# A change to a kernel

A Trainium2 kernel in raw Bass. Each change is traced through the code before it is run; then its result is given, and at the end why.

## The inputs

From the reference program:

~~~python
D_MODEL = 1024
BATCH = 1
SEQ = 512
DEPTH = 2
GRID_W = 64
CTX_LEN = 256
MIX_WIDTH = D_MODEL
F_GROUPS = 4
F_CH = MIX_WIDTH // 2 // F_GROUPS
F_WIDTH = F_GROUPS * F_CH
H_DIFF = 4
DH = MIX_WIDTH // 2 // H_DIFF // 2
DV = 2 * DH
QK_WIDTH = H_DIFF * 2 * DH
ATT_WIDTH = H_DIFF * DV
F0 = 0
Q0 = F0 + F_WIDTH
K0 = Q0 + QK_WIDTH
V0 = K0 + QK_WIDTH
G0 = V0 + ATT_WIDTH
EVEN_IN = G0 + MIX_WIDTH
CONV_WIDTH = MIX_WIDTH
CONV_K = 3
ODD_IN = 4 * CONV_WIDTH
N_EVEN = (DEPTH + 1) // 2
N_ODD = DEPTH // 2
ROPE_BASE = 10000.0
Q_BLOCK = 128
EPS = 1e-6
ATTN_SCALE = DH ** -0.5
HEAD_DIM = 64
A_HEADS = 8
A_KV = 2
B_HEADS = 8
B_KV = 2
C_HEADS = 16
D_FF = 2816
WINDOW = 128
NA_KH = 8
NA_KW = 16
ROPE_THETA = 10000.0
EVEN_IN_2 = (A_HEADS + 2 * A_KV + B_HEADS + 2 * B_KV) * HEAD_DIM
EVEN_OUT = (A_HEADS + B_HEADS) * HEAD_DIM
ODD_IN_2 = 3 * C_HEADS * HEAD_DIM
ODD_OUT = C_HEADS * HEAD_DIM
NEG_INF = -1e30
_drawn_inputs = setup_inputs
def setup_inputs(seed=0):
    out = dict(first_inputs(seed))
    for name, value in second_inputs(seed + 1).items():
        if name != "x":
            out[name + "_2"] = value
    return out
def setup_inputs(seed=0):
    import zlib
    import numpy as np
    out = dict(_drawn_inputs(seed))
    spreads = {}
    factors = {'even_q_norm': 8.0,
     'even_k_norm': 8.0,
     'even_lambda_q1': 8.0,
     'even_subln': 6.927,
     'mix_norm_2': 2.692,
     'a_q_norm_2': 8.0,
     'a_k_norm_2': 8.0,
     'b_sink_2': 64.0,
     'c_rel_bias_2': 7.107}
    for name, (base, spread) in spreads.items():
        noise = np.random.default_rng([zlib.crc32(name.encode()), seed]).standard_normal(out[name].shape)
        drawn = base * np.exp(spread * noise) if base else spread * noise
        out[name] = __import__('jax').numpy.asarray(drawn.astype(out[name].dtype))
    for name, factor in factors.items():
        out[name] = (out[name] * factor).astype(out[name].dtype)
    return out
~~~

## The kernel

This version passes the check below. Parts that the changes do not touch are left out, as marked.

~~~python
import math
from contextlib import ExitStack
import concourse.bass as bass
from concourse import mybir
import numpy as np
P = 128
F32 = mybir.dt.float32
F32R = mybir.dt.float32r
ALU = mybir.AluOpType
ACT = mybir.ActivationFunctionType
AX = mybir.AxisListType
D = 1024
# ... lines 13 to 19 left out
NA_KW = 16
# ... lines 21 to 41 left out
assert all(n % RAW == 0 for _, n in SEGMENTS)
# ... lines 43 to 51 left out
CALLS = []
# ... lines 53 to 68 left out
NEAR = ((0, DH), (DH, P), (3 * DH, P), (5 * DH, DH))
NEAR_CHUNKS = (slice(0, 4, 3), slice(0, 2), slice(1, 3), slice(2, 4))
NEAR_VALUES = [[(0, 0, 2), (3, 0, 1), (1, 1, 2)], [(2, 2, 4), (1, 2, 3), (3, 3, 4)]]
def blocks(ap, first, step):
    block = ap[:, first:first + P]
# ... lines 74 to 84 left out
def build(nc, wstream, vecs, lams, xt, ctxt, cmat, rope, dft, wmask, nmask, nbias, out):
    with ExitStack() as ctx:
# ... lines 87 to 104 left out
        pb = ctx.enter_context(nc.psum_tensor("pb", [P, 8, 512], F32))
        ident, ones, bones, by_pairs, by_partners = (mat[:, i, :] for i in range(5))
        sq = [nb[:, 0, :], nb[:, 1, :]]
        acc, sd, rstd = nb[:, 2, :], nb[:, 3, :], nb[:, 4, :]
        HALF = TOK // 2
        def area(off, a, b):
            return ar[:, off:off + a * b].rearrange("p (a b) -> p a b", a=a)
        def flat(ap):
            return ap.rearrange("p a b -> p (a b)")
        def vcol(name, i=0):
            return vec[:, VEC[name] + i:VEC[name] + i + 1]
        HA = [area(0, KT, KEYS), area(KT * KEYS, KT, KEYS)]
        DFTN = [[area(14336 + 4096 * m + 2048 * s, 4, HALF) for s in range(2)] for m in range(2)]
        FAB = [[area(22528 + 2048 * b + 1024 * s, 4, 256) for s in range(2)] for b in range(2)]
        FU = [[area(26624 + 1024 * b + 512 * s, 1, TOK)[:, 0, :] for s in range(2)] for b in range(2)]
        DFTC = [area(28672 + 256 * s, 1, 256)[:, 0, :] for s in range(2)]
        KA = [area(14336 + 3072 * s, 4, KEYS) for s in range(2)]
        QA = [area(20480 + 2048 * s, 4, TOK) for s in range(2)]
        VA = [area(24576 + 3072 * s, 6, TOK) for s in range(2)]
        PTA = [[area(3072 * b + 1536 * s, 6, 2 * P) for s in range(2)] for b in range(2)]
        YA = [area(6144 + 4096 * s, KT, TOK) for s in range(2)]
        H = [area(4096 * s, KT, TOK) for s in range(2)]
        A_FFN = [area(8192 + JT * TOK * s, JT, TOK) for s in range(2)]
        YO = [area(8192 + 4096 * s, KT, TOK) for s in range(2)]
        E_Q = [[area(8192 + 6144 * g + 2048 * s, 4, TOK) for s in range(2)] for g in range(2)]
        E_K = [[area(8192 + 6144 * g + 4096 + 512 * s, 1, TOK)[:, 0, :] for s in range(2)] for g in range(2)]
        E_VP = [[ar[:, o:o + 8 * P].rearrange("p (s k c) -> p s k c", s=2, k=4)
                 for o in (8192 + 6144 * g + 5120, 20480 + 1024 * g)] for g in range(2)]
        E_PT = [[area(4096 * b + 2048 * s, 4, TOK) for s in range(2)] for b in range(2)]
        Y2 = [area(22528 + 4096 * s, KT, TOK) for s in range(2)]
        O_V = ar[:, 8192:17408].rearrange("p (z k q c) -> p z k q c", z=18, k=4, q=2)
        O_Y = [[ar[:, 8192 + 1024 * hp + TOK * s:8192 + 1024 * hp + TOK * (s + 1)] for hp in range(KT)] for s in range(2)]
        O_QK = [[[area(2048 * b + 1024 * w + 512 * s, 1, TOK)[:, 0, :] for s in range(2)]
                 for w in range(2)] for b in range(2)]
        O_PT = [[area((4096, 25600)[side] + 2048 * s, 4, TOK) for s in range(2)] for side in range(2)]
        O_H = [area(17408 + 4096 * s, KT, TOK) for s in range(2)]
        O_P = [tb[:, :, :].rearrange("p a b -> p (a b)")[:, 3 * P * i:3 * P * (i + 1)] for i in range(10)]
        def bias_buffer(hp):
            if hp % 2:
                return nb[:, 0:2, :].rearrange("p a b -> p (a b)")[:, 0:6 * P]
            return rt[:, 2:4, :].rearrange("p a b -> p (a b)")[:, 2 * P:8 * P]
        def pbuf(u):
            return tb[:, 3 * (u % 2):3 * (u % 2) + 3, :].rearrange("p a b -> p (a b)")
        fold = tiny[:, 56:64]
        ADA_PAIRS = (0, 0, 2, 1, 1, 1, 1, 1, 1, 1, 1, 1, 1, 1, 1, 1, 1)
        V_ORDER = (3, 4, 2, 5, 0, 1)
        SUMS_AT = (9, 13, 17, 20)
        def sum0(u):
            return tiny[:, 32 + u:33 + u]
# ... lines 154 to 159 stand in the diff
        SINK = 3 * P
        def late(v):
            return 2 if v < 14 else 3
        def pair_late(w):
            return [v for v in (w - 3, w - 2) if 0 <= v < 32 and v + late(v) == w]
        def half_side(w):
            return [s for s in (w - 6, w - 5, w - 4)
                    if 0 <= s < 32 and s + 2 + late(s) + (s > 0 and s % 4 == 0) == w]
        V_BANKS = (2, 2)
        PASSES = ((0, 0), (0, 1), (1, 0))
        HI_FIRST = ((0, 0), (1, 0), (0, 1))
        W = (w_hi, w_lo)
        OWN_HOME = {}
        def weights(part, n, t=0):
            if isinstance(t, int) and t == 0 and n in OWN_HOME:
                return ar[:, OWN_HOME[n] + GW * part:OWN_HOME[n] + GW * (part + 1)]
            return W[part][:, n % SPLIT, :]
        OWN_HOME.update({SPL0["odd2_out"] + 2 + i: 17408 + 2 * GW * i for i in range(4)})
        OUT_BANKS = (0, 1, 4, 5, 0, 1, 2, 3)
        OWN_HOME.update({SPL0["even_out"] + 2 + i: 14336 + 2 * GW * i for i in range(5)})
        OWN_HOME.update({SPL0["odd_in"] + 2 + i: 24576 + 2 * GW * i for i in range(2)})
        OWN_HOME.update({SPL0["gate_in"] + 2 + i: 22528 + 2 * GW * i for i in range(2)})
        ROT_BANKS = (4, 7)
        VA_BANKS = (0, 1, 2, 4, 5, 3)
        GAINS = ("q_g", "k_g", "aq_g", "ak_g")
        def gain_of(name, partner=False):
            c = 64 + GAINS.index(name) + (4 if partner else 0)
            return tiny[:, c:c + 1]
        def axial(ap):
            return ap.rearrange("p (h c x) -> p h x c", c=2, x=32)
        def rotated(c):
            return pb[:, ROT_BANKS[calls_before(c, "rope") % 2], :]
        RING0 = COUNT["ada0"] // RAW
        ADA0 = [b.rearrange("p a b -> p (a b)") for b in (raw[:, 0:2, :], raw[:, 2:4, :], tb[:, 4:8, :], rt[:, :, :])]
        s_ada0 = [sem(f"ada0_loaded{p}") for p in range(4)]
        s_raw = [sem(f"raw_loaded{i}") for i in range(RAW)]
        s_apart = sem("first_output_group_loaded")
        APART = rt[:, 0:2, :].rearrange("p a b -> p (a b)")
        def ring_count(g):
            return 16 * (g // RAW + 1 - RING0) - (16 if g % RAW == 0 and g >= RAW0["even_out"] else 0)
        s_hi, s_half = sem("w_hi_split"), sem("w_hi_half_split")
        s_still = sem("still_zero")
        s_split, s_first = sem("w_split"), sem("w_first_half_split")
        s_group = sem("groups_multiplied")
        s_ada = sem("ada_groups_multiplied")
        s_ev = sem("banks_evacuated")
        s_ld = {n: sem("loaded_" + n) for n in ("vec", "mat", "x", "ctx", "rope", "rope2", "dft", "dftc", "x2", "wmask", "lams",
                                                 "nmask")}
# ... lines 208 to 234 left out
        at = {n: sem("attn_" + n) for n in ("s", "mx", "e", "r", "p0", "p", "t", "hi", "lo", "o", "ob", "osq", "oss",
                                            "oln", "ors", "y", "yhi", "ylo", "dg", "oad", "c")}
        bt = {n: sem("attn2_" + n) for n in ("s", "mx", "e", "sink", "r", "p", "t", "hi", "lo", "o", "yhi", "ylo")}
        ct = {n: sem("attn3_" + n) for n in ("s", "mx", "e", "p", "t", "hi", "lo", "o", "yhi", "y0", "ylo", "qk_hi", "bm", "r")}
# ... lines 239 to 241 left out
        ns = {n: sem(f"norm_{n}") for n in ("sq", "acc", "ss", "ln", "rs", "t", "hi", "lo")}
# ... lines 243 to 255 left out
        def norm0(norm, what):
            def of(k):
                if k == "n6x":
                    return KT if what in ("hi", "lo") else 0
# ... lines 260 to 278 left out
        def _(sp):
# ... lines 280 to 318 left out
        def _(pool):
            pool.memset(still[:, :], 0.0).then_inc(s_still, 1)
            pool.wait_ge(s_still, 1)
            def split(g, n, t=0, guard=True, pairs=False, after=None):
                j = n % RAW
                src, hi, lo = raw[:, j, :], weights(0, n, t), weights(1, n, t)
                if pairs:
                    src = axial(src)
                    hi, lo = (w.rearrange("p (h x c) -> p h x c", x=32, c=2) for w in (hi, lo))
# ... lines 328 to 331 left out
                pool.tensor_scalar(hi, src, 1.0, 1.0, ALU.mult, ALU.mult).then_inc(s_hi, 1)
                pool.wait_ge(s_hi, t * RAW + (n + 1))
                pool.tensor_tensor(lo, src, hi.bitcast(F32), ALU.subtract).then_inc(s_split, 1)
# ... lines 335 to 367 left out
            def sinks(w):
                if w >= 16 + 4:
                    pool.wait_ge(bt["e"], 2 * (w - 4) + 2)
                else:
                    pool.wait_ge(bt["t"], 2 * (w - 4) + 2)
                for side in range(2):
                    h = 4 * side + (w % 16) // 4
                    pool.tensor_tensor(tb[:, P_ROWS[w % 4][side], SINK:SINK + 1], vcol("sink", h), still[:, 1:2],
                                       ALU.add).then_inc(bt["sink"], 1)
            def bias_mask(w):
                hp, j = divmod(w, 4)
                first, step = NEAR[j]
# ... lines 380 to 383 left out
                for side in range(2):
                    pool.tensor_tensor(in_two(O_P[2 * (w % 5) + side][:, 0:2 * P]),
                                       in_two(masks[:, 2 * P * j:2 * P * (j + 1)]),
                                       blocks(bias_buffer(hp), 3 * P * side + first - P * (j - 1), step),
                                       ALU.subtract).then_inc(ct["bm"], 1)
            for seg, groups in SEGMENTS:
# ... lines 390 to 425 left out
                if seg == "even2_out":
                    split(g0, n0)
                    for w in range(32):
# ... lines 429 to 433 left out
                        pool.wait_ge(bt["r"], w + 1)
                        for side in range(2):
                            p = tb[:, P_ROWS[w % 4][side], (0 if w < 16 else SINK - n):(n if w < 16 else SINK)]
                            pool.tensor_scalar(p, p, tiny[:, 40 + 2 * (w % 4) + side:41 + 2 * (w % 4) + side], 1.0,
                                               ALU.mult, ALU.mult).then_inc(bt["p"], 1)
# ... lines 439 to 441 left out
                if seg == "odd2_qk":
# ... lines 443 to 447 left out
                    pool.wait_ge(ns["lo"], norm0("n6", "lo") + KT)
# ... lines 449 to 472 left out
        def _(pe):
# ... lines 474 to 478 left out
            def group(bank, n, rhs, ready=None, t=0, kn=KT, k0=0, first=True, last=True,
                      middle=None):
                arrived(n, t)
                for k in range(kn):
# ... lines 483 to 486 left out
                    for i, (a, b) in enumerate(PASSES):
                        mm = pe.matmul(pb[:, bank, :], weights(a, n, t)[:, k * P:(k + 1) * P], rhs(b, k0 + k),
                                       start=(first and k == 0 and i == 0),
                                       stop=(last and k == kn - 1 and i == 2))
                mm.then_inc(s_group, 1)
            def side_by_side(many, tile_no, n, rhs, norm, halves=False):
# ... lines 493 to 496 left out
                for k in range(KT // 2):
                    h_ready(norm, "hi")(k)
# ... lines 499 to 518 left out
            def sum_squares_late(norm, bank=7):
                pe.wait_ge(ns["acc"], norm0(norm, "acc") + KT - 1)
                pe.matmul(pb[:, bank, :], ones, acc, start=True, stop=False)
                pe.wait_ge(ns["sq"], norm0(norm, "sq") + KT)
                pe.matmul(pb[:, bank, :], ones, sq[(KT - 1) % 2], start=False, stop=True).then_inc(ns["ss"], 1)
            def sum_squares(norm, bank=7, n=TOK):
                pe.wait_ge(ns["acc"], norm0(norm, "acc") + KT)
                pe.matmul(pb[:, bank, 0:n], ones, acc[:, 0:n], start=True, stop=True).then_inc(ns["ss"], 1)
            def h_ready(norm, part="lo"):
# ... lines 528 to 557 left out
            def fold_rows(src, bank):
                for q in range(4):
                    mm = pe.matmul(pb[:, bank, 8 * q:8 * q + 8], src[:, q * P:(q + 1) * P], fold, start=True, stop=True)
# ... lines 561 to 605 left out
            def qk_extra(c):
                _, _, gain, _, roped, n = CALLS[c]
# ... lines 608 to 676 left out
            def scores_a(u):
                h, t = divmod(u, 4)
# ... lines 679 to 681 left out
                for i, (a, b) in enumerate(PASSES):
                    for n0, n1, bank in ((0, TOK, 4), (TOK, KEYS, 5)):
                        for m in range(2):
                            rows = slice(64 * m, 64 * m + 64)
                            mm = pe.matmul(pb[:, bank + 2 * m, 0:n1 - n0], QA[a][rows, h, t * P:(t + 1) * P],
# ... lines 687 to 689 left out
            def turn_a(u):
                pe.wait_ge(at["p"], u + 1)
                for half in range(2):
                    if u == 14 and half == 1:
                        even_out_part(0, 2, 3)
                    if u >= 1:
                        pe.wait_ge(at["lo"], 2 * (u - 1) + half + 1)
# ... lines 697 to 702 left out
            def values_a(p, part):
                h, t0 = p // 2, 2 * (p % 2) * P
                if part == 0:
                    pe.wait_ge(at["lo"], 4 * p + 4)
# ... lines 707 to 714 left out
            def out_sums_a(h):
                pe.wait_ge(at["oad"], h + 1)
                pe.wait_ge(at["lo"], min(8 * h + 15, 32))
# ... lines 718 to 793 left out
            def ffn(name):
# ... lines 795 to 803 left out
                with pe.Fori(0, 2) as t:
                    for m in range(4):
                        bank_free(t0 + 44 + m, t * 4)
                        for c in range(3):
                            pe.wait_ge(ft["alo"], JT * i + min(8 * c + 8, JT))
                            group(m, n0 + 44 + 3 * m + c, lambda b, k: A_FFN[b][:, k, :], None, t * 12,
                                  kn=min(8, JT - 8 * c), k0=8 * c, first=(c == 0), last=(c == 2))
                if FFN_NEXT[name] == "n8":
                    sum_squares_late(FFN_NEXT[name])
            ffn("ffn0")
            def even2_tile(m):
                bank_free(TILE0["even2"] + m)
                def extras():
                    if m == 1:
                        sum_squares("n3", 5)
                    if 1 <= m <= 10:
                        qk_extra(12 + m - 1)
                group(m % 4, SPL0["even2"] + m, lambda b, k: H[b][:, k, :], h_ready("n3") if m == 0 else None,
                      middle=extras)
            for m in range(11):
                even2_tile(m)
            def turn_v(i):
                pe.wait_ge(s_ev, TILE0["even2"] + 11 + i)
                if i == 1:
                    pe.wait_ge(s_vlo, 4)
                for t in range(4):
                    mm = pe.transpose(pb[:, V_BANKS[i], t * P:(t + 1) * P], tb[:, 6 + i, t * P:(t + 1) * P], ident)
                mm.then_inc(s_vt, 1)
            def pair_b(w):
                return w // 16, (w % 16) // 4, w % 4
            def scores_b(w):
                g, i, j = pair_b(w)
                if 2 <= w < 18:
                    pe.wait_ge(bt["e"], 2 * (w - 2) + 2)
                elif w >= 18:
                    pe.wait_ge(bt["mx"], w - 1)
                lo, hi = (0, 4) if g == 0 else (chunks_of(j)[0], chunks_of(j)[-1] + 1)
                for q, (a, b) in enumerate(PASSES):
                    for side in range(2):
                        rows = slice(64 * side, 64 * side + 64)
                        mm = pe.matmul(pb[:, S_BANKS[w % 2][side], 0:(hi - lo) * P],
                                       E_Q[g][a][rows, i, j * P:(j + 1) * P], E_K[g][b][rows, lo * P:hi * P],
                                       start=(q == 0), stop=(q == 2))
                        if q == 2:
                            mm.then_inc(bt["s"], 1)
            def turn_b(w):
                g, i, j = pair_b(w)
                for side in range(2):
# ... lines 852 to 862 stand in the diff
            BANDED = [[(1, 0, 2), (0, 0, 2), (2, 1, 2)], [(2, 2, 4), (3, 2, 4), (1, 2, 3)]]
            def values_b(half, side):
                head = half // 2
                g = head // 4
                pe.wait_ge(bt["lo"], 4 * half + 2 + side + 1)
                if side == 0 and half % 2 == 0 and head >= 1:
                    pe.wait_ge(bt["ylo"], head)
                pieces = (BANDED if g else GLOBAL)[half % 2]
                for c, (k, q0, q1) in enumerate(pieces):
                    for q, (a, b) in enumerate(PASSES):
                        mm = pe.matmul(pb[:, 2, q0 * P:q1 * P], E_VP[g][a][:, side, k, :],
                                       E_PT[side][b][:, k, q0 * P:q1 * P],
                                       start=(side == 0 and c == 0 and q == 0),
                                       stop=(side == 1 and c == len(pieces) - 1 and q == 2))
                if side == 1:
                    mm.then_inc(bt["o"], 1)
            pe.wait_ge(s_ev, TILE0["even2"] + 10)
            pe.wait_ge(s_qlo, 17)
            def out_piece(m, k0, k1):
                arrived(SPL0["even2_out"] + m)
                for k in range(k0, k1):
                    pe.wait_ge(bt["ylo"], k + 1)
                    for i, (a, b) in enumerate(PASSES):
                        mm = pe.matmul(pb[:, m, :], weights(a, SPL0["even2_out"] + m)[:, k * P:(k + 1) * P],
                                       Y2[b][:, k, :], start=(k == 0 and i == 0), stop=(k == KT - 1 and i == 2))
                if k1 == KT:
                    mm.then_inc(s_group, 1)
            for w in range(32 + 5):
                if w == 1:
                    pe.wait_ge(s_qm, 21)
                if w == 2:
                    pe.wait_ge(s_qm, 22)
                if w == 16:
                    pe.wait_ge(s_qlo, 22)
                if w < 32:
                    scores_b(w)
                if w == 0:
                    turn_v(0)
                if w == 1:
                    even2_tile(11)
                if w == 2:
                    turn_v(1)
                for v in pair_late(w):
                    turn_b(v)
                if w == 4:
                    pe.wait_ge(s_vlo, 6)
                for s in half_side(w):
                    values_b(s // 2, s % 2)
                if w == 34:
                    pe.wait_ge(bt["mx"], 31)
# ... lines 913 to 921 left out
            for half in range(2):
# ... lines 923 to 926 left out
                for i in range(4):
                    n = SPL0["odd2_v"] + 4 * half + i
                    arrived(n)
                    for kk in range(2):
                        k = 2 * i + kk
                        if half == 0:
                            pe.wait_ge(ns["lo"], norm0("n6x", "lo") + k + 1)
# ... lines 934 to 946 left out
            def scores_c(w):
                hp, j = divmod(w, 4)
# ... lines 949 to 951 left out
                first, step = NEAR[j]
                qq, kk = O_QK[hp % 2]
                for i, (a, b) in enumerate(PASSES):
                    for side in range(2):
                        rows = slice(64 * side, 64 * side + 64)
                        mm = pe.matmul(in_two(pb[:, C_BANKS[side], 0:2 * P]), qq[a][rows, j * P:(j + 1) * P],
                                       blocks(kk[b][rows, :], first, step), start=(i == 0), stop=(i == 2))
                        if i == 2:
                            mm.then_inc(ct["s"], 1)
            def turn_c(w):
                for side in range(2):
                    n = 2 * w + side
                    pe.wait_ge(ct["p"], n + 1)
                    if n >= 3:
                        pe.wait_ge(ct["lo"], n - 2)
# ... lines 967 to 971 left out
            def values_c(half, side):
                hp, which = divmod(half, 2)
                pe.wait_ge(ct["lo"], 4 * half + 2 + side + 1)
# ... lines 975 to 984 left out
            def qk_piece(n):
                m, piece = divmod(n, 4)
                if piece == 0:
                    pe.wait_ge(s_ev, TILE0["odd2_qk"] + (m - 1 if m > 1 else -4))
                    arrived(SPL0["odd2_qk"] + m)
                    if m == 0:
                        pe.wait_ge(ns["lo"], norm0("n6", "lo") + KT)
# ... lines 992 to 1037 left out
        def _(act):
# ... lines 1039 to 1045 left out
            def norm_rstd(norm, bank=7, n=TOK, dst=rstd):
# ... lines 1047 to 1049 left out
                act.activation(sd[:, 0:n], pb[:, bank, 0:n], ACT.Ln, scale=1.0 / D, bias=eps_col)\
                    .then_inc(ns["ln"], 1)
                act.wait_ge(ns["ln"], norm0(norm, "ln") + 1)
                act.activation(dst[:, 0:n], sd[:, 0:n], ACT.Exp, scale=-0.5).then_inc(ns["rs"], 1)
            def norm_hi(norm, k, dst, t_in, shift=None):
                act.wait_ge(ns["t"], norm0(norm, "t") + k + 1)
                if shift is None:
                    act.activation(dst, t_in, ACT.Copy).then_inc(ns["hi"], 1)
                else:
                    act.activation(dst, t_in, ACT.Identity, bias=shift).then_inc(ns["hi"], 1)
# ... lines 1060 to 1081 left out
            for k in range(KT):
                scale, shift = par[:, 16 + k:17 + k], par[:, 32 + k:33 + k]
                if k % 2:
                    if k >= 2:
                        act.wait_ge(ns["lo"], k - 1)
                    act.activation(pb[:, 3, :], x[:, k, :], ACT.Identity, scale=scale, bias=shift).then_inc(s_odd, 1)
                act.activation(HA[0][:, k, 0:TOK], x[:, k, :], ACT.Identity, scale=scale, bias=shift)\
                    .then_inc(ns["hi"], 1)
# ... lines 1090 to 1100 left out
            act.wait_ge(ns["lo"], norm0("n0c", "lo") + 8)
# ... lines 1102 to 1127 left out
            def qk_square(c, bank):
                n = CALLS[c][5]
                act.activation(sq[n != TOK][:, 0:n], pb[:, bank, 0:n], ACT.Square).then_inc(s_qsq, 1)
            def qk_rotate(c, bank):
                out = rotated(c)
                for i in range(4):
                    to, of = 32 * i, 32 * (i ^ 1)
                    ins = act.activation(out[to:to + 32, :], pb[of:of + 32, bank, :], ACT.Copy,
# ... lines 1136 to 1148 left out
            def qk_hi_part(c, dst):
                act.wait_ge(s_qm, c + 1)
                act.activation(dst, tb[:, 4, 0:CALLS[c][5]], ACT.Copy).then_inc(s_qhi, 1)
# ... lines 1152 to 1180 left out
            def turned_hi(v, half):
                act.wait_ge(at["t"], 2 * v + half + 1)
                act.activation(PTA[v // 2 % 2][0][:, 3 * half:3 * half + 3, (v % 2) * P:(v % 2) * P + P],
                               pb[:, 2 + half, 0:3 * P].rearrange("p (a b) -> p a b", a=3),
                               ACT.Copy).then_inc(at["hi"], 1)
# ... lines 1186 to 1231 left out
            def next_norm(norm, m, evacuated):
                act.wait_ge(s_ev, evacuated)
                if norm == "n6":
                    gain = vcol("mix_g", 8 + m)
                    act.activation(inner(H[0][:, m, :]), inner_columns(x[:, m, :]), ACT.Copy, scale=gain)
                    act.activation(edges(H[0][:, m, :]), edge_columns(x[:, m, :]), ACT.Copy, scale=gain)\
                        .then_inc(ns["hi"], 1)
                if norm in LATER:
# ... lines 1240 to 1242 left out
                    act.activation(tile(H[0], m), xtile(m), ACT.Copy, scale=scale).then_inc(ns["hi"], 1)
            def tail(norm, tile0):
# ... lines 1245 to 1247 left out
                if norm == "n1":
                    norm_rstd(norm, 3, dst=pb[:, 4, :])
                elif norm != "n3":
                    norm_rstd(norm)
            def hi_tiles(norm, shift=None, permute=False):
                for k in range(KT):
                    act.wait_ge(ns["t"], norm0(norm, "t") + k + 1)
                    dst, src = H[0][:, k, :], pb[:, 5 + k % 2, :] if norm == "n1" else tb[:, k % 2, :]
                    if permute:
                        dst, src = col_order(O_H[0][:, k, :]), by_column(src)
                    if permute and k == 6:
                        v_rows_hi(0)
                    if shift is None:
                        act.activation(dst, src, ACT.Copy).then_inc(ns["hi"], 1)
                    else:
                        act.activation(dst, src, ACT.Identity, bias=par[:, shift + k:shift + k + 1])\
                            .then_inc(ns["hi"], 1)
# ... lines 1265 to 1277 left out
                        act.wait_ge(s_ev, t * 4 + (t0 + 2 * j + 1))
                        act.activation(tb[:, 2 + j, :], tb[:, j, :], ACT.Silu).then_inc(ft["s"], 1)
                        act.wait_ge(ft["a"], t * 2 + (JT * i + j + 1))
                        act.activation(tile(A_FFN[0], t * 2 + j), tb[:, 6 + j, :], ACT.Copy)\
                            .then_inc(ft["ahi"], 1)
                act.preload_act_table_set(LN_EXP)
                tail(nxt, t0 + 44)
            ffn("ffn0")
            dest = {0: E_Q[0][0][:, 0, :], 1: E_Q[0][0][:, 1, :], 2: E_Q[0][0][:, 2, :], 3: E_Q[0][0][:, 3, :],
                    4: E_K[0][0], 5: E_K[1][0], 6: E_Q[1][0][:, 0, :], 7: E_Q[1][0][:, 1, :],
                    8: E_Q[1][0][:, 2, :], 9: E_Q[1][0][:, 3, :]}
            c = 12
            for m in range(10):
                act.wait_ge(s_group, SPL0["even2"] + m + 1)
                if CALLS[c][2] is not None:
                    qk_square(c, m % 4)
                qk_rotate(c, m % 4)
                if m > 0:
                    qk_hi_part(c - 1, dest[m - 1])
                if CALLS[c][2] is not None:
                    qk_root(c)
                if m == 0:
                    act.wait_ge(s_eps, 1)
                    act.wait_ge(s_qrs, 2 * calls_before(c, "norm") + 2)
                    norm_rstd("n3", 5, dst=acc)
                c += 1
            qk_hi_part(21, dest[9])
            wm = nb[:, 1, 0:3 * P]
            act.dma_start(wm, wmask).then_inc(s_ld["wmask"], 16)
            def v_hi(i):
                act.wait_ge(s_vt, i + 1)
                act.wait_ge(s_zero, 2 * (i + 1))
                for side in range(2):
                    cols = slice(64 * side, 64 * side + 64)
                    act.activation(E_VP[i][0][:, side, :, cols],
                                   pb[:, V_BANKS[i], :].rearrange("p (k c) -> p k c", k=4)[:, :, cols], ACT.Copy)\
                        .then_inc(s_vhi, 1)
            for w in range(32 + 6):
                for s in half_side(w - 1):
                    if s % 4 == 3:
                        head = s // 4
                        act.wait_ge(bt["o"], 2 * head + 2)
                        act.activation(Y2[0][:, head, :], pb[:, 2, :], ACT.Copy).then_inc(bt["yhi"], 1)
                for v in pair_late(w):
                    j = v % 4
                    c0, cs = (0, 4) if v < 16 else (chunks_of(j)[0], len(chunks_of(j)))
                    if v % 2 == 0 and v >= 4:
# ... lines 1325 to 1333 stand in the diff
                    n = TOK if g == 0 else P * len(chunks_of(j))
                    act.wait_ge(bt["mx"], w + 1)
                    if w == 3:
                        act.wait_ge(s_vt, 2)
                    if g == 1:
                        act.wait_ge(bt["sink"], 2 * (w - 16) + 2)
                    elif w >= 4:
                        act.wait_ge(bt["t"], 2 * (w - 4) + 2)
                    for side in range(2):
                        p, col = tb[:, P_ROWS[w % 4][side], (0 if g == 0 else SINK - n):(n if g == 0 else SINK + 1)], \
                            2 * (w % 4) + side
                        act.activation(p, pb[:, S_BANKS[w % 2][side], 0:n] if g == 0 else p, ACT.Exp,
                                       bias=tiny[:, 8 + col:9 + col], accum_out=tiny[:, 16 + col:17 + col])\
                            .then_inc(bt["e"], 1)
                if w in (0, 2):
                    v_hi(w // 2)
            tail("n4", TILE0["even2_out"])
            act.dma_start(rt[:, 0:3, :].rearrange("p a b -> p (a b)")[:, 0:8 * P], nmask)\
                .then_inc(s_ld["nmask"], 16)
            ffn("ffn1")
            ffn("ffn2")
            def v_rows_hi(half):
                act.wait_ge(s_group, SPL0["odd2_v"] + 4 * half + 4)
                for t in range(4):
                    act.activation(O_V[:, 8 * half + 2:8 * half + 10, t, 0, :],
                                   pb[:, 4 * half + t, :].rearrange("p (z c) -> p z c", z=8), ACT.Copy,
                                   scale=rcol[:, t:t + 1]).then_inc(s_vhi, 1)
            act.wait_ge(s_csum, 1)
            act.activation(tiny[:, 48:52], pb[:, 6, 0:4], ACT.Ln, scale=1.0 / D, bias=eps_col).then_inc(s_rcol, 1)
            act.wait_ge(s_rcol, 1)
            act.activation(rcol, tiny[:, 48:52], ACT.Exp, scale=-0.5).then_inc(s_rcol, 1)
            act.wait_ge(s_rcol, 2)
            hi_tiles("n6", permute=True)
            v_rows_hi(1)
            def load_bias(hp):
                act.dma_start(bias_buffer(hp).rearrange("p (h c) -> p h c", h=2),
                              nbias[2 * hp:2 * hp + 2].rearrange("h p c -> p h c")).then_inc(s_nb[hp % 2], 16)
            def qk_hi(m):
                i, w = divmod(m, 2)
                if i >= 2:
                    act.wait_ge(ct["s"], 8 * (i - 1))
                act.wait_ge(s_group, SPL0["odd2_qk"] + m + 1)
                act.activation(O_QK[i % 2][w][0], pb[:, m % 2, :], ACT.Copy, scale=-SCALE if w == 0 else 1.0)\
                    .then_inc(ct["qk_hi"], 1)
            load_bias(0)
            load_bias(1)
            qk_hi(0)
            qk_hi(1)
            for w in range(32 + 5):
                if w % 2 == 1 and (w + 3) // 2 < 16:
                    qk_hi((w + 3) // 2)
                if w >= 6 and w % 2 == 0:
                    half = (w - 6) // 2
                    hp, which = divmod(half, 2)
# ... lines 1388 to 1398 left out
                if 2 <= w < 34:
# ... lines 1400 to 1403 left out
                    for side in range(2):
                        n = 2 * v + side
                        act.wait_ge(ct["t"], n + 1)
                        act.activation(O_PT[side][0][:, NEAR_CHUNKS[j], j * P:(j + 1) * P],
                                       in_two(pb[:, CT_BANKS[n % 3], 0:2 * P]),
                                       ACT.Copy).then_inc(ct["hi"], 1)
                if w < 32:
                    hp, j = divmod(w, 4)
# ... lines 1412 to 1425 left out
        def _(dve):
# ... lines 1427 to 1468 left out
            def norm_now(norm, k, src, rs, scale, t_buf):
                if k >= 2:
                    dve.wait_ge(ns["lo"], norm0(norm, "lo") + k - 1)
                dve.scalar_tensor_tensor(t_buf, src, scale, rs, ALU.mult, ALU.mult).then_inc(ns["t"], 1)
            def norm_lo(norm, k, dst_lo, dst_hi, t_buf, shift=None):
                dve.wait_ge(ns["hi"], norm0(norm, "hi") + k + 1)
                if shift is None:
                    dve.wait_ge(ns["t"], norm0(norm, "t") + k + 1)
                    dve.tensor_tensor(dst_lo, t_buf, dst_hi, ALU.subtract).then_inc(ns["lo"], 1)
                else:
                    dve.wait_ge(ns["t"], norm0(norm, "t") + k + 1)
                    dve.scalar_tensor_tensor(dst_lo, t_buf, shift, dst_hi, ALU.add, ALU.subtract)\
                        .then_inc(ns["lo"], 1)
            dve.wait_ge(s_xr, KT)
            def n0_even(k):
                if k >= 2:
                    dve.wait_ge(ns["lo"], k - 1)
                dve.tensor_scalar(pb[:, 2, :], x[:, k, :], par[:, 16 + k:17 + k], par[:, 32 + k:33 + k],
                                  ALU.mult, ALU.add).then_inc(s_even, 1)
            def n0_lo(k):
                dve.wait_ge(s_odd if k % 2 else s_even, k // 2 + 1)
                dve.wait_ge(ns["hi"], k + 1)
                dve.tensor_tensor(HA[1][:, k, 0:TOK], pb[:, 2 + k % 2, :], HA[0][:, k, 0:TOK].bitcast(F32),
                                  ALU.subtract).then_inc(ns["lo"], 1)
# ... lines 1493 to 1524 left out
            for m in range(6):
# ... lines 1526 to 1531 left out
                if 1 <= m < 5:
                    g = m - 1
                    for half in range(2):
                        dve.wait_ge(s_fab_hi, 2 * g + half + 1)
                        dst = [FAB[g % 2][s][:, 2 * half:2 * half + 2, :].rearrange("p a b -> p (a b)")
                               for s in range(2)]
                        dve.tensor_tensor(dst[1], pb[:, 4 + half, :], dst[0].bitcast(F32), ALU.subtract)\
# ... lines 1539 to 1547 left out
            def qk_gain(c, bank):
                _, _, gain, scale, roped, n = CALLS[c]
# ... lines 1550 to 1553 left out
                if not roped:
                    dve.wait_ge(s_qsq, calls_before(c, "norm") + 1)
                    dve.tensor_scalar(tb[:, 5, 0:n], pb[:, bank, 0:n], scale, None, ALU.mult).then_inc(s_qcx, 1)
# ... lines 1557 to 1560 left out
                dve.scalar_tensor_tensor(tb[:, 1, :], pb[:, bank, :], scale, rt[:, 0 if gain is not None else 2, :],
# ... lines 1562 to 1573 left out
            def qk_done(c, evacuated):
                _, _, gain, scale, roped, n = CALLS[c]
# ... lines 1576 to 1594 left out
            def qk_lo_part(c, hi, lo):
                dve.wait_ge(s_qhi, c + 1)
                dve.tensor_tensor(lo, tb[:, 4, 0:CALLS[c][5]], hi.bitcast(F32), ALU.subtract).then_inc(s_qlo, 1)
# ... lines 1598 to 1613 left out
            def v_part_lo(n):
                t = V_ORDER[n]
                bank = VA_BANKS[t]
                dve.wait_ge(s_vhi, n + 1)
                dve.tensor_tensor(VA[1][:, t, :], pb[:, bank, :], VA[0][:, t, :].bitcast(F32), ALU.subtract)\
                    .then_inc(s_ev if bank < 4 else s_vlo, 1)
# ... lines 1620 to 1629 left out
            def turned_lo(v, half):
                cols = slice((v % 2) * P, (v % 2) * P + P)
                dst = [PTA[v // 2 % 2][part][:, 3 * half:3 * half + 3, cols] for part in range(2)]
                dve.wait_ge(at["hi"], 2 * v + half + 1)
                dve.tensor_tensor(dst[1], pb[:, 2 + half, 0:3 * P].rearrange("p (a b) -> p a b", a=3),
                                  dst[0].bitcast(F32), ALU.subtract).then_inc(at["lo"], 1)
# ... lines 1636 to 1699 left out
            def update(norm, m, bank, scale, permute=False):
                xm, src = xtile(m), pb[:, bank, :]
# ... lines 1702 to 1704 left out
            def tail(norm, seg, groups_per_tile, group0, tile0, scale, permute=False, bank0=0, banks=None):
# ... lines 1706 to 1710 left out
                for m in range(8):
# ... lines 1712 to 1715 left out
                    if norm == "n6":
                        dve.wait_ge(ns["hi"], norm0("n6x", "hi") + m + 1)
                        dve.wait_ge(s_ev, tile0 + m + 1)
                        hi, gain = H[0][:, m, :].bitcast(F32), vcol("mix_g", 8 + m)
                        dve.scalar_tensor_tensor(inner(H[1][:, m, :]), inner_columns(x[:, m, :]), gain, inner(hi),
                                                 ALU.mult, ALU.subtract)
                        for side in range(2):
                            ins = dve.scalar_tensor_tensor(edges(H[1][:, m, :])[:, side], edge_columns(x[:, m, :])[:, side],
                                                           gain, edges(hi)[:, side], ALU.mult, ALU.subtract)
                        ins.then_inc(ns["lo"], 1)
                    if norm in LATER:
                        gain, i = LATER[norm]
                        dve.wait_ge(ns["hi"], norm0(norm, "hi") + m + 1)
                        dve.wait_ge(s_ev, tile0 + m + 1)
                        dve.scalar_tensor_tensor(H[1][:, m, :], x[:, m, :], vcol(gain, i + m),
                                                 H[0][:, m, :].bitcast(F32), ALU.mult, ALU.subtract)\
                            .then_inc(ns["lo"], 1)
# ... lines 1733 to 1742 left out
            def norm_tiles(norm, scale, shift=None, permute=False):
                dve.wait_ge(ns["rs"], norm0(norm, "rs") + 1)
                root, t_buf = (pb[:, 4, :], pb[:, 5:7, :]) if norm == "n1" else (rstd, tb[:, 0:2, :])
                for k in range(KT + 1):
                    if k < KT:
                        norm_now(norm, k, x[:, k, :], root, scale(k), t_buf[:, k % 2, :])
                    if k >= 1:
                        q = k - 1
                        lo, hi, t_in = H[1][:, q, :], H[0][:, q, :].bitcast(F32), t_buf[:, q % 2, :]
                        if permute:
                            lo, hi, t_in = col_order(O_H[1][:, q, :]), col_order(O_H[0][:, q, :].bitcast(F32)), \
# ... lines 1754 to 1756 left out
                        norm_lo(norm, q, lo, hi, t_in, None if shift is None else shift(q))
# ... lines 1758 to 1841 left out
            wm = nb[:, 1, 0:3 * P]
            minus_sink = tiny[:, 48:56].rearrange("p (s i) -> p s i", s=2)
            def reciprocals(v):
                c = 2 * (v % 4)
                dve.wait_ge(bt["e"], 2 * v + 2)
                dve.reciprocal(tiny[:, 40 + c:42 + c], tiny[:, 16 + c:18 + c]).then_inc(bt["r"], 1)
            for w in range(32 + 6):
                if 1 <= w < 17 and w != 2:
                    reciprocals(w - 1)
                if w < 32:
                    g, i, j, c = w // 16, (w % 16) // 4, w % 4, 2 * (w % 4)
                    dve.wait_ge(bt["s"], 2 * w + 2)
                    s0, s1 = S_BANKS[w % 2]
                    if g == 0:
                        dve.tensor_reduce(tiny[:, 8 + c:10 + c], pb[:, s0:s1 + 1, :], AX.X, ALU.max, negate=True)\
                            .then_inc(bt["mx"], 1)
                    else:
                        cs = chunks_of(j)
                        n, first = P * len(cs), (cs[0] - j + 1) * P
                        if w == 16:
                            dve.wait_ge(s_ld["wmask"], 16)
                        dve.wait_ge(bt["t"], 2 * (w - 4) + 2)
                        b = 32 + 2 * (w % 2)
                        for side in range(2):
                            link(dve.tensor_tensor_reduce(tb[:, P_ROWS[w % 4][side], SINK - n:SINK],
                                                          pb[:, S_BANKS[w % 2][side], 0:n], wm[:, first:first + n],
                                                          1.0, -3.0e38, ALU.add, ALU.max,
                                                          tiny[:, b + side:b + side + 1]))
                        dve.scalar_tensor_tensor(tiny[:, 8 + c:10 + c], tiny[:, b:b + 2], -1.0, minus_sink[:, :, i],
                                                 ALU.mult, ALU.min).then_inc(bt["mx"], 1)
                if 17 <= w < 33:
                    reciprocals(w - 1)
                if w == 1:
                    v_lo(0)
                    reciprocals(1)
                    v_copy(1)
                if w == 3:
                    v_lo(1)
                for s in half_side(w - 1):
                    if s % 4 == 3:
                        head = s // 4
                        dve.wait_ge(bt["yhi"], head + 1)
                        dve.tensor_tensor(Y2[1][:, head, :], pb[:, 2, :], Y2[0][:, head, :].bitcast(F32),
                                          ALU.subtract).then_inc(bt["ylo"], 1)
                for v in pair_late(w):
                    j = v % 4
                    c0, cs = (0, 4) if v < 16 else (chunks_of(j)[0], len(chunks_of(j)))
                    for side in range(2):
# ... lines 1890 to 1896 stand in the diff
            ffn("ffn2")
            def v_rows_lo(half):
                for t in range(4):
                    dve.wait_ge(s_vhi, 10 + 4 * half + t + 1)
                    dst = [O_V[:, 8 * half + 2:8 * half + 10, t, s, :] for s in range(2)]
                    dve.scalar_tensor_tensor(dst[1], pb[:, 4 * half + t, :].rearrange("p (z c) -> p z c", z=8),
                                             rcol[:, t:t + 1], dst[0].bitcast(F32), ALU.mult, ALU.subtract)\
                        .then_inc(s_ev, 1)
            norm_tiles("n6", lambda k: vcol("mix_g", 8 + k), permute=True)
            v_rows_lo(1)
            def qk_lo(m):
                i, w = divmod(m, 2)
                dve.wait_ge(ct["qk_hi"], m + 1)
                dve.scalar_tensor_tensor(O_QK[i % 2][w][1], pb[:, m % 2, :], -SCALE if w == 0 else 1.0,
                                         O_QK[i % 2][w][0].bitcast(F32), ALU.mult, ALU.subtract)\
                    .then_inc(s_ev, 1)
            qk_lo(0)
            qk_lo(1)
            for w in range(32 + 5):
                if w % 2 == 1 and (w + 3) // 2 < 16:
                    qk_lo((w + 3) // 2)
                if w >= 6 and w % 2 == 0:
                    half = (w - 6) // 2
                    hp, which = divmod(half, 2)
                    dve.wait_ge(ct["yhi"], 2 * half + 2)
                    cols = slice(2 * P * which, 2 * P * (which + 1))
                    for side in range(2):
                        rows = slice(64 * side, 64 * side + 64)
                        dve.tensor_tensor(nb[rows, 2, 0:2 * P], pb[0:64, 7, 2 * P * side:2 * P * (side + 1)],
                                          O_Y[0][hp][rows, cols].bitcast(F32), ALU.subtract).then_inc(ct["y0"], 1)
                    for side in range(2):
                        rows = slice(64 * side, 64 * side + 64)
                        dve.wait_ge(ct["y0"], 2 * half + side + 1)
                        dve.tensor_tensor(O_Y[1][hp][rows, cols], pb[64:128, 7, 2 * P * side:2 * P * (side + 1)],
                                          nb[rows, 2, 0:2 * P], ALU.add).then_inc(ct["ylo"], 1)
                if w < 32:
                    j, c = w % 4, 2 * (w % 4)
                    n = 2 * P
                    dve.wait_ge(ct["s"], 2 * w + 2)
                    dve.wait_ge(ct["bm"], 2 * w + 2)
                    for side in range(2):
                        p = O_P[2 * (w % 5) + side][:, 0:n]
                        dve.tensor_tensor_reduce(p, pb[:, C_BANKS[side], 0:n], p, 1.0, 3.0e38, ALU.add, ALU.min,
                                                 tiny[:, 8 + c + side:9 + c + side]).then_inc(ct["mx"], 1)
                if 2 <= w < 34:
                    v = w - 2
                    j = v % 4
                    for side in range(2):
                        dst = [O_PT[side][part][:, NEAR_CHUNKS[j], j * P:(j + 1) * P] for part in range(2)]
                        n = 2 * v + side
                        dve.wait_ge(ct["hi"], n + 1)
                        dve.tensor_tensor(dst[1], in_two(pb[:, CT_BANKS[n % 3], 0:2 * P]),
                                          dst[0].bitcast(F32), ALU.subtract).then_inc(ct["lo"], 1)
# ... lines 1950 to 1960 left out
def constants():
# ... lines 1962 to 1991 left out
    for j, (first, step) in enumerate(NEAR):
        for b in range(2):
            token = first + step * b + k
# ... lines 1995 to 1999 left out
def kernel(**inputs):
# ... lines 2001 to 2041 left out
    wstream = np.concatenate([parts[name] for name, _ in SEGMENTS])
# ... lines 2043 to 2059 left out
    for cc in range(NA_KW):
        for r in range(ROWS):
            first = 32 + (NA_KW - 1) - NA_KW - cc
            nb_[:, cc, r] = rel[:, ROWS - 1 - r:2 * ROWS - 1 - r, first:first + 3 * NA_KW].transpose(0, 2, 1)
# ... lines 2064 to 2077 left out
~~~

## The check

Each version is built for the chip and then run in the instruction-level simulator with its race detector on. The run must end, and the outputs must be finite and agree with the reference within bounds. A version can fail by a data race, a semaphore race, a deadlock, NaN or inf, wrong values, a read of memory that it has not written, or a refusal by the build. The simulator fills memory that was never written with NaN and refuses most reads of bytes that still belong to an earlier tile. The race detector takes semaphore waits and drains, with what follows from them, as order. Queue order serves between TensorE's matmuls and transposes, except in the row-tile case below; on another engine it does not order a compute instruction's write after an earlier compute instruction's read, whatever the distance. It also counts as data races, when nothing orders them, two engines on one PSUM bank and 32-partition quadrant, reads included; two matmuls from different row tiles of one tiling mode into one bank and quadrant; and two Pool instructions in which different Q7 cores both read or both write the same 16 partitions, the cores being counted from each operand's start partition. A wait on an engine's compute instruction covers its earlier compute instructions. Most reads of SBUF or PSUM bytes last written under another tensor's name are refused, padding included.

## Change 1, to the kernel above

~~~diff
--- before.py
+++ after.py
@@ -154,6 +154,21 @@
         C_WIN = tb[:, 3, 0:KT * 38].rearrange("p (k c) -> p k c", k=KT)
         S_BANKS = ((0, 1), (4, 5))
         T_BANKS = (3, 6, 7)
+        def turned(n):
+            w, side = divmod(n, 2)
+            if w < 16:
+                return T_BANKS[n % 3], 0, n - 3
+            a, b, c = T_BANKS[2], T_BANKS[0], T_BANKS[1]
+            if w % 4 == 0:
+                return a, 2 * P * side, max(2 * w - 4, 29)
+            if w % 4 == 1:
+                return (c, 0, 2 * w - 3) if side else (b, 0, max(2 * w - 5, 30))
+            if w % 4 == 2:
+                return (b, 0, 2 * w - 2) if side else (a, 0, 2 * w - 3)
+            return c, 2 * P * side, 2 * w - 3
+        def turn_place_b(n, width):
+            bank, first, _ = turned(n)
+            return pb[:, bank, first:first + width]
         C_BANKS = (4, 5)
         CT_BANKS = (2, 3, 6)
         P_ROWS = ((5, 3), (0, 1), (2, 4), (6, 7))
@@ -852,11 +867,11 @@
                     n = 2 * w + side
                     pe.wait_ge(bt["p"], n + 1)
                     if n >= 3:
-                        pe.wait_ge(bt["lo"], n - 2)
+                        pe.wait_ge(bt["lo"], turned(n)[2] + 1)
                     cs = 4 if g == 0 else len(chunks_of(j))
                     off = 0 if g == 0 else SINK - cs * P
                     for c in range(cs):
-                        mm = pe.transpose(pb[:, T_BANKS[n % 3], c * P:(c + 1) * P],
+                        mm = pe.transpose(turn_place_b(n, cs * P)[:, c * P:(c + 1) * P],
                                           tb[:, P_ROWS[w % 4][side], off + c * P:off + (c + 1) * P], ident)
                     mm.then_inc(bt["t"], 1)
             GLOBAL = [[(k, 2 * half, 2 * half + 2) for k in range(4)] for half in range(2)]
@@ -1325,9 +1340,9 @@
                         act.wait_ge(bt["o"], v // 2 - 1)
                     for side in range(2):
                         n = 2 * v + side
-                        act.wait_ge(bt["t"], n + 1)
+                        act.wait_ge(bt["t"], 2 * v + 2 if v >= 16 and j in (0, 3) else n + 1)
                         act.activation(E_PT[side][0][:, c0:c0 + cs, j * P:(j + 1) * P],
-                                       pb[:, T_BANKS[n % 3], 0:cs * P].rearrange("p (a b) -> p a b", a=cs),
+                                       turn_place_b(n, cs * P).rearrange("p (a b) -> p a b", a=cs),
                                        ACT.Copy).then_inc(bt["hi"], 1)
                 if w < 32:
                     g, j = w // 16, w % 4
@@ -1890,7 +1905,7 @@
                         n = 2 * v + side
                         dst = [E_PT[side][part][:, c0:c0 + cs, j * P:(j + 1) * P] for part in range(2)]
                         dve.wait_ge(bt["hi"], n + 1)
-                        dve.tensor_tensor(dst[1], pb[:, T_BANKS[n % 3], 0:cs * P].rearrange("p (a b) -> p a b", a=cs),
+                        dve.tensor_tensor(dst[1], turn_place_b(n, cs * P).rearrange("p (a b) -> p a b", a=cs),
                                           dst[0].bitcast(F32), ALU.subtract).then_inc(bt["lo"], 1)
             tail("n4", "even2_out", 1, SPL0["even2_out"], TILE0["even2_out"], lambda m: 1.0)
             ffn("ffn1")
~~~

### Trace

Step 1, the diff hunk by hunk.
- Definitions: `turned(n)` returns (bank, first column, index of the earlier turn whose `lo` must be done); `turn_place_b(n, width)` slices `pb` with it. PSUM banks 3, 6, 7.
- `turn_b` on PE: the wait becomes `pe.wait_ge(bt["lo"], turned(n)[2] + 1)`, and the transpose target becomes `turn_place_b(n, cs * P)`.
- ACT: the wait on `bt["t"]` becomes `2 * v + 2` for `v >= 16 and j in (0, 3)`, and the source of the `Copy` is `turn_place_b`.
- DVE: the PSUM source of the subtract that makes `lo` is `turn_place_b`; its wait on `bt["hi"]` stays `n + 1`.

Step 2, the bank table. `T_BANKS = (3, 6, 7)`, so a=7, b=3, c=6. For w < 16 the old rule stays: n=29 is bank 7, n=30 bank 3, n=31 bank 6. From w=16:
- w=16: n=32 bank 7 col 0, n=33 bank 7 col 256, prior max(28,29)=29.
- w=17: n=34 bank 3, prior max(29,30)=30; n=35 bank 6, prior 31.
- w=18: n=36 bank 7, prior 33; n=37 bank 3, prior 34.
- w=19: n=38 and 39 bank 6 at cols 0 and 256, prior 35.
- w=20: n=40 and 41 bank 7, prior 36.
- w=21: n=42 bank 3, prior 37; n=43 bank 6, prior 39.
- w=22: n=44 bank 7, prior 41; n=45 bank 3, prior 42.
- w=31: n=62 and 63 bank 6, prior 59, which is w=29 side 1 in bank 6.
Does each prior index name the last user of the same bank? Checked against the table: 29 in 7, 30 in 3, 31 in 6, 33 in 7, 34 in 3, 35 in 6, 36 in 7, 37 in 3, 39 in 6. All match, and the pattern repeats with period 4. PE overwriting data still to be read is excluded by `turned(n)[2] + 1`, since DVE's `lo` itself waits on ACT's `hi` of that n.

Step 3, widths. `chunks_of` has its definition in lines not printed. The pieces in `BANDED` use chunk 0 for tiles 0 and 1, chunk 1 for tiles 0 to 2, chunk 2 for tiles 1 to 3 and chunk 3 for tiles 2 and 3, so tiles j=0 and 3 have two chunks and j=1 and 2 have three. Side 1 of a shared bank then covers 256 to 511, inside the 512 columns, and the two sides are disjoint. For three chunks first is 0 and the width 384. The views have the same shape as before, and a four-chunk turn occurs only for w < 16, at column 0. fp32 transposes into fp32 PSUM at aligned columns stay legal. No accumulation is using a bank that these transposes write, so the cleared bits do no harm.

Step 4, could the new waits deadlock? The old threshold was n-2. New thresholds: n=32 gives 30 (old 30), n=33 gives 30 (old 31), n=34 gives 31 (old 32), n=35 gives 32 (old 33), n=36 gives 34 (old 34), n=37 gives 35 (old 35), n=38 and n=39 give 36 (old 36 and 37). None is stronger than before. ACT now waits for `bt["t"]` at 2v+2 before side 0. PE's side 1 turn needs `bt["p"]` at 2w+2 and `lo` at the prior value, neither of which depends on ACT's `hi` of side 0 of the same pair. The cycle does not exist.

Step 5, PE against ACT in a shared bank. Could ACT read n=32 in bank 7 while PE writes n=33 there? `act.wait_ge(bt["t"], 2 * v + 2 if v >= 16 and j in (0, 3) else n + 1)` gives 34 for v=16, which is the count after n=33's last transpose. That pairing is ordered. DVE's read of n=32 waits on ACT's `hi` of n=32, which came after the same wait, so PE and DVE are ordered too.

Step 6, ACT against DVE in a shared bank. ACT's loop for v=16 issues: wait t >= 34, Copy from bank 7 cols 0:256 with `bt["hi"]` to 33; wait t >= 34, already satisfied, Copy from bank 7 cols 256:512 with `bt["hi"]` to 34. DVE's loop issues: `dve.wait_ge(bt["hi"], n + 1)` with 33, then the subtract reading bank 7 cols 0:256 with `bt["lo"]` to 33; then wait 34 and the subtract on cols 256:512.
Is DVE's read for n=32 ordered against ACT's Copy for n=33? DVE starts once `hi` reaches 33. At that instant ACT is free to run its Copy for n=33. For order in one direction DVE would need `hi` >= 34 before n=32, and its wait asks only 33. For order in the other direction ACT would need `bt["lo"]` >= 33 before n=33, and the ACT body for a side holds only the wait on `bt["t"]` and the activation. The one earlier wait, on `bt["o"]` at v // 2 - 1 = 7, concerns an earlier half. So nothing orders them.
Both operands cover all 128 partitions of bank 7, hence every quadrant. The Trainium skill's PSUM page says that ScalarE and VectorE on one bank and quadrant collide even when both read and even at disjoint columns, and that guarding must go by bank and quadrant. The check counts the same thing, reads included.

Step 7, was this pairing present before? With `T_BANKS[n % 3]`, n and n+1 always lay in different banks, so ACT's read of n+1 and DVE's read of n met in different banks. For the three-chunk pairs the new table keeps that: n=34 in 3 and n=35 in 6, n=36 in 7 and n=37 in 3. Only the shared-bank pairs lose it.

Step 8, does it recur? v=19 puts n=38 and 39 in bank 6, v=20 puts n=40 and 41 in bank 7, v=23, 24, 27, 28 and 31 do likewise. Across pairs, could ACT reading n=40 (bank 7) meet DVE on n=39 (bank 6)? Different banks, harmless. For n=36 in bank 7, PE has waited for `lo` of 33, and ACT follows PE's `t`.

Step 9, weighing. Bank reuse, widths, PE ordering and deadlock freedom all close. The values would be right in a numeric sense. The unordered ACT Copy of n=33 against the DVE subtract of n=32 in bank 7 is met at v=16 on every schedule, since no semaphore separates them. Forecast: the race detector reports a PSUM bank conflict between the Activation and Vector engines.

Verdict before the run: it fails with a data race (chance of passing: 4 in 100).

### Result

The version failed with a data race.

~~~text
PsumBankConflict: PSUM bank conflict (core 0): DVE READ(pb) and the earlier Activation READ(pb) both use PSUM bank 7, partitions 0-31, and nothing orders them: the earlier instruction is Activation instruction #507 and engine DVE is only synchronized with Activation instructions through #506.
Prior Instruction I-10767 : ACT Activation wait:S[attn2_t]>=34 out=[dt.float32r@ar_set+4096:[[30720, 128], [512, 2], [1, 128]]] in=[dt.float32@pb_set+3840:[[4096, 128], [1, 256]], 0, 1, 0] func=ActivationFunctionType.Copy  update:S[attn2_hi]++1
Current Instruction I-13025 : DVE TensorTensor wait:S[attn2_hi]>=33 out=[dt.float32r@ar_set+2048:[[30720, 128], [512, 2], [1, 128]]] in=[dt.float32@pb_set+3584:[[4096, 128], [1, 256]], dt.float32@ar_set:[[30720, 128], [512, 2], [1, 128]]] op=AluOpType.subtract  update:S[attn2_lo]++1
~~~

## Trying a fix

Step 6 found this fault: ACT #507, waiting for attn2_t>=34, is the side 1 Copy of n=33 (offset 3840, column 256 of bank 7), while DVE, waiting only for attn2_hi>=33, reads n=32 at offset 3584 and is ordered through #506. DVE must wait for both Copies.

~~~diff
--- before.py
+++ after.py
@@ -1905,5 +1905,5 @@
                         n = 2 * v + side
                         dst = [E_PT[side][part][:, c0:c0 + cs, j * P:(j + 1) * P] for part in range(2)]
-                        dve.wait_ge(bt["hi"], n + 1)
+                        dve.wait_ge(bt["hi"], 2 * v + 2 if v >= 16 and j in (0, 3) else n + 1)
                         dve.tensor_tensor(dst[1], turn_place_b(n, cs * P).rearrange("p (a b) -> p a b", a=cs),
                                           dst[0].bitcast(F32), ALU.subtract).then_inc(bt["lo"], 1)
~~~

For v=16 DVE now waits for attn2_hi>=34, so both Copies from bank 7 precede both subtracts; every shared pair gets the same order. No deadlock arises: ACT's second Copy needs only attn2_t>=34, and PE's side 1 turn needs lo of an earlier turn. The next user of the bank waits for lo. The remaining risk is in left-out lines that reuse banks 6 or 7 after w=31, now that n=62 and 63 end in bank 6. Chance of passing: 85 in 100.

The patched version passed the check.

The run confirms that the DVE wait closes the fault and that the build and values hold; the patched version was not run on a chip. It cures: for side 1 the count equals the old one, so only side 0 of the shared-bank pairs gains order. Given up there is the overlap of ACT's second Copy with DVE's first subtract. The forecast's risk in left-out lines did not show in the check. No other printed place needs mending.

## Why change 1 failed

The deciding rule is on the Trainium skill's PSUM page and in the check: two engines on one bank and quadrant collide, reads and disjoint columns included. In the starting kernel `T_BANKS[n % 3]` protected these lines by putting neighbouring turns in different banks. A chip would be exposed as well: that page reports the collision error and wrong data for ScalarE and VectorE reads.

The trace in hindsight. Step 6 decided it, and step 7 named the protection that was lost. The bank and prior table of step 2, the thresholds of step 4 and the shared pairs of step 8 (v=16, 19, 20, 23, 24, 27, 28, 31) recount correctly. Step 3 took the widths from `BANDED`, since `chunks_of` is left out; the message's 256-element operands confirm two chunks for v=16. The pass of the patched version supports steps 4 and 5, on the waits and on PE against the readers.

To carry over. When two tiles that used separate PSUM banks are packed into one, check every pair of engines that touch the same 32-partition quadrant of that bank, reader against reader included: a per-tile semaphore count that orders the same columns does not by itself order the neighbour's columns.
